# A change to a kernel

A Trainium2 kernel in raw Bass. Each change is traced through the code before it is run; then its result is given, and at the end why.

## The inputs

From the reference program:

~~~python
D_MODEL = 1024
BATCH = 1
SEQ = 512
DEPTH = 1
ATTN_HEADS = 8
ATTN_KV_HEADS = 2
ATTN_GROUP = ATTN_HEADS // ATTN_KV_HEADS
ATTN_HEAD_DIM = 64
ATTN_WIDTH = ATTN_HEADS * ATTN_HEAD_DIM
KV_WIDTH = ATTN_KV_HEADS * ATTN_HEAD_DIM
WINDOW = 128
ATTN_BLOCK = 128
HGRN_HEADS = 4
HGRN_DK = 128
HGRN_DV = 128
HGRN_WIDTH = HGRN_HEADS * HGRN_DK
HGRN_V_WIDTH = HGRN_HEADS * HGRN_DV
HGRN_CHUNK = 32
N_BRANCHES = 2
IN_WIDTH = ATTN_WIDTH + 2 * KV_WIDTH + 2 * HGRN_WIDTH + 2 * HGRN_V_WIDTH + N_BRANCHES * D_MODEL
PEER_HEADS = 8
PEER_N_KEYS = 128
PEER_N_EXPERTS = PEER_N_KEYS * PEER_N_KEYS
PEER_KEY_DIM = 128
PEER_TOPK = 16
PEER_TOKEN_BLOCK = 128
EPS = 1e-6
MASK_VALUE = -1e30
NSA_HEADS = 8
NSA_KV_GROUPS = 2
NSA_HPG = NSA_HEADS // NSA_KV_GROUPS
NSA_HEAD_DIM = 64
NSA_WIDTH = NSA_HEADS * NSA_HEAD_DIM
NSA_KV_WIDTH = NSA_KV_GROUPS * NSA_HEAD_DIM
CMP_BLOCK = 32
CMP_STRIDE = 16
CMP_HIDDEN = 128
SLC_BLOCK = 64
SLC_TOPK = 16
WINDOW_2 = 512
N_BRANCH = 3
MLA_HEADS = 8
def setup_inputs(seed=0):
    out = dict(first_inputs(seed))
    for name, value in second_inputs(seed + 1).items():
        if name != "x":
            out[name + "_2"] = value
    return out
def setup_inputs(seed=0):
    import zlib
    import numpy as np
    out = dict(_drawn_inputs(seed))
    spreads = {}
    factors = {'hgrn_lb_logits': 4.482,
     'hgrn_norm_g': 3.29,
     'norm_final_g': 2.875,
     'ada_b_2': 8.0,
     'norm_g_2': 8.0,
     'cmp_pos_2': 8.0,
     'cmp_k_w1_2': 6.258,
     'cmp_k_w2_2': 5.691,
     'q_norm_g_2': 8.0,
     'w_q_up_2': 2.933,
     'kv_norm_g_2': 8.0,
     'final_norm_g_2': 2.843}
    for name, (base, spread) in spreads.items():
        noise = np.random.default_rng([zlib.crc32(name.encode()), seed]).standard_normal(out[name].shape)
        drawn = base * np.exp(spread * noise) if base else spread * noise
        out[name] = __import__('jax').numpy.asarray(drawn.astype(out[name].dtype))
    for name, factor in factors.items():
        out[name] = (out[name] * factor).astype(out[name].dtype)
    return out
~~~

## The kernel

This version passes the check below. Parts that the changes do not touch are left out, as marked.

~~~python
from contextlib import ExitStack
import numpy as np
import concourse.bass as bass
from concourse import mybir
F32 = mybir.dt.float32
F32R = mybir.dt.float32r
BF16 = mybir.dt.bfloat16
I32 = mybir.dt.int32
U32 = mybir.dt.uint32
ALU = mybir.AluOpType
ACT = mybir.ActivationFunctionType
AX = mybir.AxisListType
P = 128
T = 512
NT = T // P
D = 1024
KD = D // P
HEADS = 8
NEG = -1e30
HG = 4
CHUNK = 32
EXP_N = 128
TOPK = 16
# ... lines 24 to 53 left out
def program(nc, io):
    top = ExitStack()
    def sb(stack, name, shape, dt=F32):
        return stack.enter_context(nc.sbuf_tensor(name, shape, dt))
# ... lines 58 to 60 left out
        used.update(s.num for s in out)
# ... lines 62 to 72 left out
    ps = top.enter_context(nc.psum_tensor("ps", [P, 8, 512], F32))
# ... lines 74 to 81 left out
    def cst(name):
        a, w = CST[name]
        return cf[:, a:a + w]
# ... lines 85 to 98 left out
    class Turner:
        def __init__(self):
            self.loaded = [top.enter_context(nc.semaphore(f"tn_loaded{k}")) for k in range(3)]
            self.stored = [top.enter_context(nc.semaphore(f"tn_stored{k}")) for k in range(3)]
            self.turned = top.enter_context(nc.semaphore("tn_turned"))
# ... lines 104 to 109 left out
        def load(self, sp):
            j, n = self.n_load, len(self.src) * self.unit
            if j - self.first >= n:
                sp.wait_ge(self.turned, j - n + self.unit)
# ... lines 114 to 119 left out
        def after(self, sp):
            j = self.n_store
            k = (j - self.first) // self.unit % len(self.dst)
            sp.wait_ge(self.turned, j + self.unit)
            rows = u_rows[j * EXP_N:(j + self.unit) * EXP_N]
            for q in range(4):
                sp.dma_start(rows[:, q * 256:(q + 1) * 256].rearrange("(b l) d -> l b d", l=32),
                             self.dst[k][32 * q:32 * q + 32].rearrange("l j b k d -> l (j b) (k d)")).then_inc(self.stored[k], 16)
# ... lines 128 to 135 left out
        def turn(self, v):
# ... lines 137 to 144 left out
            nc.vector.transpose(self.dst[b][:, x], self.src[a][:, x].rearrange("p k (b l) -> p b k l", b=4)).then_inc(self.turned, 1)
# ... lines 146 to 157 left out
    class Weights:
# ... lines 159 to 167 left out
        def make_hi(self, act, i):
            act.wait_ge(self.loaded[i % RING], 16 * (i // RING + 1))
            nc.scalar.activation(self.hi[:, i % 2], self.raw[:, i % RING], ACT.Copy).then_inc(self.hi_ready, 1)
        def make_lo(self, pool, i):
            pool.wait_ge(self.hi_ready, i + 1)
            nc.gpsimd.tensor_tensor(self.lo[:, i % 2], self.raw[:, i % RING], self.hi[:, i % 2].bitcast(F32),
                                    ALU.subtract).then_inc(self.lo_ready, 1)
    def norm_stage(name, src, kt, mean, gain, shift=None, dst_hi=None, dst_lo=None, dst=None, ahead=None, store=None, keep=None):
        with ExitStack() as st:
# ... lines 177 to 186 left out
            if ahead is not None or store is not None:
                @block.sync
                def _(sp):
# ... lines 190 to 193 left out
                    if store is not None:
                        for k in range(kt):
                            sp.wait_ge(y_ready, k + 1)
                            sp.dma_start(store[:, k], dst[:, k]).then_inc(stored, 16)
                        sp.wait_ge(stored, 16 * kt)
            @block.scalar
            def _(act):
# ... lines 201 to 208 left out
                nc.scalar.activation(rstd[:], ps[:, 0], ACT.Sqrt, bias=cst("eps")).then_inc(root_ready, 1)
                if dst is None:
                    for k in range(kt):
                        act.wait_ge(y_ready, k + 1)
                        nc.scalar.activation(both(dst_hi[:, k]), normed(k), ACT.Copy).then_inc(hi_ready, 1)
# ... lines 214 to 219 left out
            def _(v):
                step = Chain(v, dve)
                def make_lo(k):
                    nc.vector.tensor_tensor(both(dst_lo[:, k]), normed(k), both(dst_hi[:, k]).bitcast(F32), ALU.subtract).then_inc(lo_dve, 1)
# ... lines 224 to 243 left out
            if dst is None:
                @block.gpsimd
                def _(pool):
# ... lines 247 to 249 left out
                    for k in range(0, kt, 2):
                        pool.wait_ge(hi_ready, k + 1)
                        nc.gpsimd.tensor_tensor(both(dst_lo[:, k]), normed(k), both(dst_hi[:, k]).bitcast(F32),
                                                ALU.subtract).then_inc(lo_pool, 1)
# ... lines 254 to 350 left out
    def attention_stage(name, jobs, units, chunks=NT, turns=0):
# ... lines 352 to 354 left out
        with ExitStack() as st:
# ... lines 356 to 360 left out
            scores_ready, negmax_ready, exp_ready, prob_ready, turned, copied, pv_done, unit_out, dve, sinkexp = sems(
# ... lines 362 to 374 left out
            def _(pe):
                def pv(g):
# ... lines 377 to 380 left out
                    pe.wait_ge(copied, last_job[g] + 1)
# ... lines 382 to 386 left out
                for i in range(n + 4):
                    if i < n:
# ... lines 389 to 392 left out
                        bias = job["bias"]
# ... lines 394 to 399 left out
                    if i >= 3 and i - 3 < n:
# ... lines 401 to 403 left out
                        if j >= NPT:
                            pe.wait_ge(copied, j - NPT + 1)
# ... lines 406 to 408 left out
                        mm.then_inc(turned, 1)
# ... lines 410 to 414 left out
            def _(v):
# ... lines 416 to 428 left out
                for j in range(n + 4):
                    if j < n:
# ... lines 431 to 437 left out
                            chain(nc.vector.tensor_scalar(m[:, 1:2], m[:, 0:1], job["scale"], job["sink"], ALU.mult, ALU.max))
                            nc.vector.tensor_scalar(m[:, 1:2], m[:, 1:2], -1.0, None, ALU.mult).then_inc(negmax_ready, 1)
                        else:
                            nc.vector.tensor_scalar(m[:, 1:2], m[:, 0:1], -job["scale"], None, ALU.mult).then_inc(negmax_ready, 1)
# ... lines 442 to 450 left out
            def _(act):
                def copy(j):
                    job = jobs[j]
                    g = job["group"]
                    act.wait_ge(turned, j + 1)
# ... lines 456 to 459 left out
                    nc.scalar.activation(ptT[:, g % 2, c0:c0 + chunks, q * P:(q + 1) * P],
                                         ps[:, 3 + j % NPT, 0:chunks * P].rearrange("p (c q) -> p c q", c=chunks),
                                         ACT.Copy).then_inc(copied, 1)
                for j in range(n + 2):
                    if j < n:
                        job = jobs[j]
                        act.wait_ge(negmax_ready, j + 1)
                        if j >= NPB:
                            act.wait_ge(turned, j - NPB + 1)
# ... lines 469 to 471 left out
                        ins = nc.scalar.activation(prob[:, j % NPB, 0:job["n"]], ps[:, score_banks[j % NS], 0:job["n"]], ACT.Exp,
                                                   bias=nm, scale=job["scale"], accum_out=r[:, 0:1])
# ... lines 474 to 505 left out
        for i, (name, dst) in enumerate(panels):
# ... lines 507 to 535 left out
    def running_sum(_, chain):
        src, dst = bA, bB
        for s in (1, 2, 4, 8, 16):
# ... lines 539 to 542 left out
            src, dst = dst, src
# ... lines 544 to 567 left out
    turned, last_turn = with_turns([("v", vt[:])] + [(f"hv {i}", hv[:, i]) for i in range(4)], hg[:, 2:4])
# ... lines 569 to 598 left out
    with ExitStack() as st:
# ... lines 600 to 609 left out
        for g, h in enumerate(order):
            base, i = 64 * (h // 4), h % 4
            for b in range(NT):
# ... lines 613 to 616 left out
                jobs.append(dict(scores=[(qT[rows, i, b * P:(b + 1) * P], kT[rows, k0:k0 + nk], 0, nk)], n=nk,
                                 scale=0.125, bias=[(cb[:, a0:a0 + nk], 0, nk)], gate=None, sink=sinks[:, h:h + 1],
# ... lines 619 to 647 left out
    with ExitStack() as st:
        tok = sb(st, "kdec_tok", [P, HG, NT, P])
        NST = 8
# ... lines 651 to 653 left out
        S = dict(zip(names, sems(st, " ".join("hg_" + x for x in names))))
# ... lines 655 to 661 left out
        def _(act):
            for t in range(NT):
                act.wait_ge(S["turned"], t + 1)
                nc.scalar.activation(tok[:, :, t], ps[:, t % 2].rearrange("p (h d) -> p h d", h=HG), ACT.Copy).then_inc(S["tokc"], 1)
            for t in range(NT):
                act.wait_ge(S["o"], t + 1)
                nc.scalar.activation(hf[:, :, t * P:(t + 1) * P], ps[:, 6 + t % 2].rearrange("p (h s) -> p h s", h=HG),
                                     ACT.Copy).then_inc(S["oe"], 1)
        @block.vector
        def _(v):
# ... lines 672 to 674 left out
            for c in range(NC_):
# ... lines 676 to 684 left out
                if c < NC_ - 1:
# ... lines 686 to 688 left out
                    if (c + 1) % 4 == 0 and c + 1 >= NST:
                        v.wait_ge(S["o"], (c + 1 - NST) // 4 + 1)
# ... lines 691 to 701 left out
        def _(pe):
            for t in range(NT):
# ... lines 704 to 707 left out
                mm.then_inc(S["turned"], 1)
# ... lines 709 to 745 left out
    with ExitStack() as st:
# ... lines 747 to 750 left out
        S = dict(zip(names, sems(st, " ".join("hn_" + x for x in names))))
        block = st.enter_context(nc.Block())
        @block.scalar
        def _(act):
            nc.scalar.activation(sq[:], hf[:], ACT.Square).then_inc(S["sq"], 1)
            for h in range(HG):
# ... lines 757 to 759 left out
                nc.scalar.activation(rt[:, h % 2], ps[:, h], ACT.Sqrt, bias=cst("eps")).then_inc(S["root"], 1)
            for h in range(HG):
                act.wait_ge(S["y"], h + 1)
                nc.scalar.activation(y_hi[:, 4 + h], hg[:, h], ACT.Copy).then_inc(S["hi"], 1)
        @block.tensor
        def _(pe):
            pe.wait_ge(S["sq"], 1)
            for h in range(HG):
                nc.tensor.matmul(ps[:, h], cst("mean128"), sq[:, h], start=True, stop=True).then_inc(S["mean"], 1)
        @block.vector
        def _(v):
            step = Chain(v, S["dve"])
# ... lines 772 to 777 left out
            for h in range(HG):
                v.wait_ge(S["hi"], h + 1)
                nc.vector.tensor_tensor(y_lo[:, 4 + h], hg[:, h], y_hi[:, 4 + h].bitcast(F32), ALU.subtract).then_inc(S["lo"], 1)
# ... lines 781 to 783 left out
    with ExitStack() as st:
        ga = sb(st, "ga", [P, 2, T])
        gh = sb(st, "gh", [P, 2, T])
        part = sb(st, "part", [P, 2, T])
# ... lines 788 to 824 left out
    NPICK = HEADS * TOPK
    ND = 2
    TD = ND * P
    NG = NT - ND
    val = sb(pr, "val", [P, NT, HEADS, 2, TOPK])
    idx = sb(pr, "idx", [P, NT, HEADS, 2, TOPK], U32)
    rows_n2 = sb(pr, "rows_n2", [P, 2, KD, TD])
    expert = sb(pr, "expert", [P, NG, NPICK], U32)
    gate = sb(pr, "gate", [P, NT, HEADS, TOPK])
    i1T = sb(pr, "i1T", [P, TD])
    i2T = sb(pr, "i2T", [P, TD])
    gT = sb(pr, "gT", [P, TD])
# ... lines 837 to 851 left out
    with ExitStack() as stq:
# ... lines 853 to 866 left out
        def rank(i):
            return lambda bank, chain: top16(chain, NT, lambda t: bank[:, t * P:(t + 1) * P],
                                             lambda t: val[:, t, i // 2, i % 2], lambda t: idx[:, t, i // 2, i % 2], rest_q)
# ... lines 870 to 874 left out
        norm_stage("n2", xT, KD, cst("mean1024"), lambda k: vec("norm_ffn_g", k), dst_hi=act_hi, dst_lo=act_lo, ahead=weights, keep=rows_n2)
# ... lines 876 to 880 left out
        for kind, i in order:
# ... lines 882 to 884 left out
            else:
                specs.append(dict(kind="X", pe=scores(i), on="dve", evac=rank(i), after=[place["q", i]]))
        tsrc = sb(stq, "tsrc3", [P, 2, 2, KD, P])
        tdst = sb(stq, "tdst3", [P, 2, 2, 4, KD, 32])
        turner.begin([tsrc[:, k] for k in range(2)], [tdst[:, k] for k in range(2)], 2, T_PQ)
        panel_stage("pq", PAN["peerq"], with_side(specs, lambda u, s: 1 * (s["on"] == "dve")), weights=weights)
        with nc.Block() as block:
            @block.sync
            def _(sp):
                turner.drain(sp)
# ... lines 895 to 913 stand in the diff
            for n, w in names:
# ... lines 915 to 926 stand in the diff
            at += w
        w_rank = at - x0
        at = x0
        for n, w in (("stage", 2 * EXP_N * TS), ("rowm", 2 * TB * EXP_N), ("colm", 2 * TB * EXP_N)):
            size[n] = (at, w)
            at += w
        w_gates = at - x0
        at = x0
        for n, w in (("vd", RJ * D), ("gj", 2 * GB * TD), ("ulate", (NU - U_EARLY) * D), ("vlate", 4 * D)):
# ... lines 936 to 943 stand in the diff
            x = arena[:, a:a + w]
            return x if dt == F32 else x.bitcast(dt)
        hrows = cut("hrows").rearrange("p (t d) -> p t d", d=D)
        ud = cut("ud").rearrange("p (r k e) -> p r k e", r=RJ, e=P)
        junk = cut("junk", BF16).rearrange("p (x d) -> p x d", d=D)
        acc = cut("acc").rearrange("p (t d) -> p t d", d=D)
        park = cut("park").rearrange("p (r t) -> p r t", t=TD)
# ... lines 951 to 959 stand in the diff
        best = cut("best").rearrange("p (h k) -> p h k", h=HEADS)
        pos = cut("pos", U32).rearrange("p (h k) -> p h k", h=HEADS)
        posh = cut("posh", U32).rearrange("p (a h k) -> p a h k", a=2, h=HEADS)
        posx = cut("posx").rearrange("p (a n) -> p a n", a=4)
        posf = cut("posf").rearrange("p (a n) -> p a n", a=2)
        ptile = cut("ptile").rearrange("p (x a n) -> p x a n", x=2, a=2)
        turn_in = cut("turn_in").rearrange("p (a t n) -> p a t n", a=2, t=ND)
        stage = cut("stage").rearrange("p (b c t) -> p b c t", b=2, c=EXP_N)
        rowm = cut("rowm").rearrange("p (b x e) -> p b x e", b=2, x=TB)
        colm = cut("colm").rearrange("p (b x e) -> p b x e", b=2, x=TB)
        vd = cut("vd").rearrange("p (r d) -> p r d", r=RJ)
        gj = cut("gj").rearrange("p (r s c t) -> p r s c t", r=2, s=NST, c=GB)
        gates_m = gates.rearrange("c r t -> (c r t)")[0:NST * P * EXP_N * TS].rearrange("(s r c t) -> s r c t", s=NST, r=P, c=EXP_N)
        ada_w = cut("ada_w").rearrange("p (x i k e) -> p x i k e", x=2, i=4, k=KD)
        ada_row = cut("ada_row")[0:1].rearrange("p (x n) -> p x n", x=2)
        c_act = sb(st, "c_act", [P, KD])
        out_ab = cut("park")[:, 0:ND * D].rearrange("p (t d) -> p t d", d=D)
        gsum = sb(st, "gsum", [P, NT, HEADS])
# ... lines 978 to 984 stand in the diff
        stored = sems(st, "gx_stored0 gx_stored1")
        ada_loaded = sems(st, "gx_ada_loaded0 gx_ada_loaded1")
        u_landed = sems(st, " ".join(f"gx_u_landed{k}" for k in range(NU)))
        v_landed = sems(st, " ".join(f"gx_v_landed{k}" for k in range(NV)))
# ... lines 989 to 994 stand in the diff
        def _(sp):
            def load_u(j):
                if j >= RJ:
                    sp.wait_ge(S["h"], j - RJ + 1)
                sp.dma_start(ud[:, j % RJ], io["u"][j]).then_inc(ud_landed[j % RJ], 16)
            for j in range(RJ):
                load_u(j)
            for g in range(6):
                if g >= 2:
# ... lines 1004 to 1012 stand in the diff
                sp.wait_ge(stored[b], 16 * NST // 2)
            for j in range(EXP_N):
                if j % GB == 0:
                    b = j // GB
                    if b >= 2:
                        sp.wait_ge(S["w"], (b - 1) * GB)
                    sp.dma_start(gj[:, b % 2], gates_m[:, :, j:j + GB].rearrange("s r c t -> r s (c t)")).then_inc(gj_landed[b % 2], 16)
                if j >= RJ:
                    sp.wait_ge(S["out"], j - RJ + 1)
                sp.dma_start(vd[:, j % RJ], io["v"][j]).then_inc(vd_landed[j % RJ], 16)
                if j + NPK < EXP_N:
                    load_u(j + NPK)
        @block.gpsimd
        def _(pool):
            def fetch(dst, table, n, landed):
                t, k = divmod(n, NPICK)
                nc.gpsimd.indirect_dma_start(
                    out=dst, out_offset=None, in_=table,
                    in_offset=bass.IndirectOffsetOnAxis(ap=expert[:, t, k:k + 1], axis=0)).then_inc(landed, 16)
            def fetch_u(n):
                if n % NPICK == 0:
                    pool.wait_ge(S["expert"], n // NPICK + 1)
                if n == U_EARLY:
                    for b in range(2):
                        pool.wait_ge(stored[b], 16 * NST // 2)
                if n >= NU:
                    pool.wait_ge(S["dot"], n - NU + 1)
                fetch(u_slot[n % NU], u_rows, n, u_landed[n % NU])
            def fetch_v(n):
                if n == 0:
                    pool.wait_ge(S["hrows"], NG)
                if n >= NV:
                    pool.wait_ge(S["pv"], n - NV + 1)
                fetch(v_slot[n % NV], v_rows, n, v_landed[n % NV])
            for n in range(U_EARLY):
                fetch_u(n)
                if n >= LAG:
                    fetch_v(n - LAG)
            for n in range(U_EARLY, NP_ + LAG):
                if n < NP_:
                    fetch_u(n)
                fetch_v(n - LAG)
        @block.vector
        def _(v):
# ... lines 1057 to 1063 stand in the diff
                                                  val[:, t, :, 0, a0:a1].unsqueeze(3).broadcast_to(shape),
                                                  val[:, t, :, 1, 0:nb].unsqueeze(2).broadcast_to(shape), ALU.add)
                step(ins)
                step(top16(step, HEADS, lambda h: cand[:, h], lambda h: best[:, h], lambda h: pos[:, h], rest))
                nc.vector.tensor_tensor(gate[:, t], best, best[:, :, 0:1].broadcast_to([P, HEADS, TOPK]),
                                        ALU.subtract).then_inc(S["shifted"], 1)
                nc.vector.tensor_scalar(posh[:, 0], pos, 4, None, ALU.logical_shift_right)
                nc.vector.tensor_copy(posx[:, 2], pos.rearrange("p h k -> p (h k)"))
                step(nc.vector.tensor_scalar(posh[:, 1], pos, 2, None, ALU.logical_shift_right))
                step(nc.vector.tensor_copy(posx[:, 0:2], posh.rearrange("p a h k -> p a (h k)")))
                step(nc.vector.tensor_scalar(posx[:, 1], posx[:, 1], 12.0, None, ALU.subtract))
                step(nc.vector.tensor_tensor(posf[:, 0], posx[:, 0], posx[:, 1], ALU.max))
                step(nc.vector.tensor_scalar(posx[:, 3], posf[:, 0], 4.0, 48.0, ALU.mult, ALU.add))
# ... lines 1077 to 1091 stand in the diff
                step(nc.vector.tensor_reduce(gsum[:, t], gate[:, t], AX.X, ALU.add))
# ... lines 1093 to 1102 stand in the diff
                    step(ins)
                    nc.vector.scalar_tensor_tensor(out=expert[:, t - ND], in0=ptile[:, x % 2, 1], scalar=float(EXP_N), in1=ptile[:, x % 2, 0],
                                                   op0=ALU.mult, op1=ALU.add).then_inc(S["expert"], 1)
            for x in range(NT):
                rank(x)
                if x:
                    finish(x - 1)
            finish(NT - 1)
            a, b = VEC["ada_b"][0], VEC["norm_g_2"][0]
            v.wait_ge(S["ada_columns"], 6)
            step(nc.vector.tensor_tensor(mod[:], ps[:, 7, 0:24], vecs[:, a:a + 24], ALU.add))
            step(nc.vector.tensor_scalar(gain2[:], mod[:, 8:16], 1.0, None, ALU.add))
# ... lines 1115 to 1131 stand in the diff
            def weigh_panel(j):
                v.wait_ge(S["dgelu"], j + 1)
                b = j // GB
                v.wait_ge(gj_landed[b % 2], 16 * (b // 2 + 1))
                w = park[:, j % NPK].rearrange("p (s t) -> p s t", s=NST)
                nc.vector.tensor_tensor(w, w, gj[:, b % 2, :, j % GB], ALU.mult).then_inc(S["w"], 1)
            def dot(n):
                g, x = divmod(n, G)
                if n == 0:
                    v.wait_ge(S["hrows"], NG)
                if x == 0 and g >= 2:
                    v.wait_ge(S["gelu"], g - 1)
                v.wait_ge(u_landed[n % NU], 16 * (n // NU + 1))
                if n >= 2:
                    v.wait_ge(S["dot"], n - 1)
                nc.vector.tensor_tensor_reduce(out=junk[:, n % 2], in0=u_slot[n % NU], in1=hrows[:, n // NPICK], scale=1.0, scalar=0.0,
                                               op0=ALU.mult, op1=ALU.add, accum_out=dots[:, g % 2, x:x + 1]).then_inc(S["dot"], 1)
            def weigh(g):
                t, k = ND + g // PERT, G * (g % PERT)
# ... lines 1151 to 1155 left out
            def add_row(n):
                t, k = divmod(n, NPICK)
                g, x = divmod(n, G)
                v.wait_ge(S["weight"], g + 1)
                v.wait_ge(v_landed[n % NV], 16 * (n // NV + 1))
                row, by, out = v_slot[n % NV], wt[:, g % 3, x:x + 1], acc[:, t]
                if k == 0:
                    nc.vector.tensor_scalar(out, row, by, None, ALU.mult).then_inc(S["pv"], 1)
                else:
                    v.wait_ge(S["pv"], n)
                    nc.vector.scalar_tensor_tensor(out=out, in0=row, scalar=by, in1=out, op0=ALU.mult, op1=ALU.add).then_inc(S["pv"], 1)
            def add(x):
                t = (ND, 0, 1, ND + 1)[x]
                v.wait_ge(S["oturn"], x + 1)
                for c in range(2):
                    dst = xT[:, 4 * c:4 * c + 4, t * P:(t + 1) * P]
# ... lines 1172 to 1174 left out
            for g in range(EXP_N + 2):
# ... lines 1176 to 1184 left out
                if g == PERT + 8:
                    add(0)
            for x in range(1, NT):
                add(x)
        @block.scalar
        def _(act):
            for t in range(NG):
                act.wait_ge(S["hturn"], t + 1)
                for c in range(2):
                    ins = nc.scalar.activation(hrows[:, t].rearrange("p (q k l) -> p k q l", q=4, l=32)[:, 4 * c:4 * c + 4],
                                               ps[:, 4 + 2 * t + c].rearrange("p (k q l) -> p k q l", k=4, l=32), ACT.Copy)
                ins.then_inc(S["hrows"], 1)
            def gate_exp(x):
                t = ORD[x]
                act.wait_ge(S["shifted"], x + 1)
                nc.scalar.activation(gate[:, t], gate[:, t], ACT.Exp).then_inc(S["expd"], 1)
            a = VEC["c"][0]
            nc.scalar.activation(c_act[:], vecs[:, a:a + KD], ACT.Silu).then_inc(S["c_act"], 1)
            for g in range(6):
# ... lines 1204 to 1206 left out
                nc.scalar.activation(ada_row[:, g % 2], ps[0:1, 2 + g % 2], ACT.Copy).then_inc(S["ada_copied"], 1)
                if g in (2, 5):
                    gate_exp(0 if g == 2 else 1)
            def panel(j):
                act.wait_ge(S["h"], j + 1)
                if j == 0:
                    act.wait_ge(S["ada_columns"], 6)
# ... lines 1214 to 1230 stand in the diff
                    act.wait_ge(S["weight"], j - 1)
                nc.scalar.activation(ge[:, j % 2], dots[:, j % 2], ACT.Gelu).then_inc(S["gelu"], 1)
                if j + NPK < EXP_N:
                    panel(j + NPK)
            act.wait_ge(S["out"], EXP_N)
            for t in range(ND):
                for c in range(2):
                    ins = nc.scalar.activation(out_ab[:, t, c * T:(c + 1) * T], ps[:, 4 + 2 * t + c], ACT.Copy)
                ins.then_inc(S["osum"], 1)
        @block.tensor
        def _(pe):
            for t in range(NG):
                for m in range(KD):
# ... lines 1244 to 1256 stand in the diff
                if j == 0:
                    pe.wait_ge(S["copied_t"], 1)
                for t in range(ND):
                    for c in range(2):
                        mm = nc.tensor.matmul(ps[:, 4 + 2 * t + c], park[:, j % NPK, t * P:(t + 1) * P], vd[:, j % RJ, c * T:(c + 1) * T],
                                              start=j == 0, stop=j == EXP_N - 1)
                mm.then_inc(S["out"], 1)
            def turn(a, src):
                for t in range(ND):
                    mm = nc.tensor.transpose(ps[:, 4 + a, t * P:(t + 1) * P], src(t), ident)
                return mm
            def turn_out(x):
                t = (ND, 0, 1, ND + 1)[x]
                if x >= 2:
                    pe.wait_ge(S["oadd"], x - 1)
                if t < ND:
                    pe.wait_ge(S["osum"], t + 1)
                    if x == 1:
                        pe.wait_ge(S["dgelu"], EXP_N)
                else:
                    pe.wait_ge(S["pv"], (t - ND + 1) * NPICK)
                src = out_ab[:, t] if t < ND else acc[:, t - ND]
# ... lines 1279 to 1281 left out
            pe.wait_ge(S["hrows"], NG)
            pe.wait_ge(S["c_act"], 1)
            def columns(g):
                pe.wait_ge(S["ada_copied"], g + 1)
                for i in range(4):
                    mm = nc.tensor.matmul(ps[:, 7, 4 * g + i:4 * g + i + 1], ada_row[:, g % 2, i * P:(i + 1) * P], ident[0:1, 0:1],
                                          start=True, stop=True)
                mm.then_inc(S["ada_columns"], 1)
            for g in range(6):
                pe.wait_ge(ada_loaded[g % 2], 64 * (g // 2 + 1))
                if g >= 2:
                    pe.wait_ge(S["ada_copied"], g - 1)
                for k in range(KD):
                    mm = nc.tensor.matmul(ps[0:1, 2 + g % 2], c_act[:, k:k + 1], ada_w[:, g % 2, :, k], start=k == 0, stop=k == KD - 1)
                mm.then_inc(S["ada_rows"], 1)
# ... lines 1297 to 1303 stand in the diff
            turn(1, lambda t: turn_in[:, 1, t])
            pe.wait_ge(S["gates"], ND + 1)
            turn(2, lambda t: gate[:, t].rearrange("p h k -> p (h k)")).then_inc(S["turned"], 1)
# ... lines 1307 to 1317 stand in the diff
                if j + NPK < EXP_N:
                    hidden(j + NPK)
                if j == PERT + 6:
                    turn_out(0)
            for x in range(1, NT):
                turn_out(x)
    pr.close()
# ... lines 1325 to 1330 left out
    norm_stage("nf", xT, KD, cst("mean1024"), lambda k: vec("norm_final_g", k), dst=xT)
# ... lines 1332 to 1342 left out
    with ExitStack() as st:
# ... lines 1344 to 1416 left out
        def hidden(bank, chain):
            for a in range(2):
                ins = nc.scalar.activation(hid[:, a, :, 0:NCMP], bank[:, a * 64:a * 64 + 2 * NCMP].rearrange("p (g n) -> p g n", g=2), ACT.Silu)
            return ins
# ... lines 1421 to 1450 left out
        def cmp_normed(_, chain):
# ... lines 1452 to 1454 left out
            gates = glt[:, :, 0:24].rearrange("p q (h b) -> p q h b", b=3)[:, :, :, 0]
# ... lines 1456 to 1534 left out
    with ExitStack() as st:
# ... lines 1536 to 1539 left out
        with nc.Block() as block:
# ... lines 1541 to 1549 left out
            def _(pe):
                pe.wait_ge(ld, 32)
                def rotate(h):
# ... lines 1553 to 1555 left out
                    nc.tensor.matmul(ps[64:96, 6 + h % 2], cst("rot32")[64:96], qm[64:96, h], start=True, stop=True).then_inc(rt, 1)
# ... lines 1557 to 1573 left out
            def _(act):
                for h in range(HEADS):
                    act.wait_ge(qp, h + 1)
                    nc.scalar.activation(qm[0:96, h], ps[0:96, h % 2], ACT.Copy).then_inc(qe, 1)
                    act.wait_ge(kp, h + 1)
                    nc.scalar.activation(km[0:64, h], ps[0:64, 2 + h % 2], ACT.Copy).then_inc(ke, 1)
                for t in range(NT):
                    act.wait_ge(vp, t + 1)
                    nc.scalar.activation(vm[:, t], ps[:, 4 + t % 2], ACT.Copy).then_inc(ve, 1)
            @block.vector
            def _(v):
                step = Chain(v, dve)
                r = slice(64, 96)
                for h in range(HEADS):
# ... lines 1588 to 1590 left out
                    nc.vector.tensor_tensor(qm[r, h], qm[r, h], tmp[r, h % 2], ALU.add).then_inc(ap, 1)
# ... lines 1592 to 1594 left out
    def causal_job(lhs, rhs, q, scale, gate, group):
        nk = (q + 1) * P
        return dict(scores=[(lhs[..., q * P:(q + 1) * P], rhs[..., 0:nk], 0, nk)], n=nk, scale=scale,
                    bias=[(causal, q * P, nk)], gate=gate, sink=None, group=group, query=q, chunk0=0)
# ... lines 1599 to 1644 left out
def host_constants():
# ... lines 1646 to 1689 left out
    bias = np.where(mask > 0, 0, NEG)
# ... lines 1691 to 1697 left out
def lay_out(a):
# ... lines 1699 to 1703 left out
    part = [w[:, o[i]:o[i + 1]] for i in range(9)]
# ... lines 1705 to 1713 left out
    part = [w[:, o[i]:o[i + 1]] for i in range(13)]
# ... lines 1715 to 1749 left out
def build(nc, shapes, stop=""):
    io = {"stop": stop}
    for name, (shape, dt) in shapes.items():
        io[name] = nc.dram_tensor("in_" + name, shape, dt, kind="ExternalInput").ap()
    io["out"] = nc.dram_tensor("out_0", [P, KD, T], F32, kind="ExternalOutput").ap()
    io["gates"] = nc.dram_tensor("gates", [EXP_N, P, T], F32, kind="Internal").ap()
# ... lines 1756 to 1764 left out
~~~

## The check

Each version is built for the chip and then run in the instruction-level simulator with its race detector on. The run must end, and the outputs must be finite and agree with the reference within bounds. A version can fail by a data race, a semaphore race, a deadlock, NaN or inf, wrong values, a read of memory that it has not written, or a refusal by the build. The simulator fills memory that was never written with NaN and refuses most reads of bytes that still belong to an earlier tile.

## Change 1, to the kernel above

~~~diff
--- before.py
+++ after.py
@@ -895,19 +895,21 @@
     acts.close()
     gates = io["gates"]
     with ExitStack() as st:
-        NU, NV = 6, 10
-        U_EARLY, V_EARLY = 4, 2
+        NU, U_EARLY = 8, 6
         LAG = 2
         G = 2
         NP_ = NG * NPICK
         PERT = NPICK // G
         RJ = 3
         GB = 4
-        NPK = 47
+        NPK_A, NPK_B = 18, 8
+        NPK = NPK_A + NPK_B
         TB, TS = 4, 32
         NSTEP, PER, NST = TD // TB, TS // TB, TD // TS
+        BETWEEN, PART = NSTEP // NPK_B, 2
         ORD = list(range(ND, ND + 1)) + list(range(ND)) + list(range(ND + 1, NT))
         NCAND = 4 * TOPK + 4 * (TOPK - 4)
+        STRIDE = 8.0 * EXP_N
         size = {}
         def layout(names):
             at = 0
@@ -915,12 +917,12 @@
                 size[n] = (at, w)
                 at += w
             return at
-        W_FIX = layout([("hrows", NG * D), ("ud", RJ * D), ("junk", D), ("acc", NG * D), ("urow", U_EARLY * D),
-                        ("park", NPK * TD), ("turn_in", 2 * ND * NPICK)])
+        W_FIX = layout([("hrows", NG * D), ("ud", RJ * D), ("urow", U_EARLY * D),
+                        ("vrow", 2 * D), ("junk", D), ("acc", NG * D), ("park", NPK * TD), ("turn_in", 2 * ND * NPICK)])
         top_of = {}
         x0 = W_FIX
         at = x0
-        for n, w in (("onehot", 2 * 2 * HEADS * TOPK * TOPK), ("idf", 2 * HEADS * 2 * TOPK), ("rest", HEADS * NCAND), ("cand", HEADS * NCAND),
+        for n, w in (("far", 2 * 2 * HEADS * TOPK * TOPK), ("idf", 2 * HEADS * 2 * TOPK), ("rest", HEADS * NCAND), ("cand", HEADS * NCAND),
                      ("best", HEADS * TOPK), ("pos", HEADS * TOPK), ("posh", 2 * HEADS * TOPK), ("posx", 4 * HEADS * TOPK),
                      ("posf", 2 * HEADS * TOPK), ("ptile", 2 * 2 * NPICK)):
             size[n] = (at, w)
@@ -936,8 +938,8 @@
             size[n] = (at, w)
             at += w
         w_late = at - x0
-        size["ada_w"] = (size["park"][0], 8 * D)
-        size["ada_row"] = (size["park"][0] + 8 * D, 2 * T)
+        size["ada_w"] = (size["junk"][0], 8 * D)
+        size["ada_row"] = (size["junk"][0] + 8 * D, 2 * T)
         arena = sb(st, "arena", [P, x0 + max(w_rank, w_gates, w_late)])
         def cut(name, dt=F32):
             a, w = size[name]
@@ -951,9 +953,10 @@
         u_slot = [cut("urow")[:, k * D:(k + 1) * D] for k in range(U_EARLY)]
         u_slot += [cut("ulate")[:, k * D:(k + 1) * D] for k in range(NU - U_EARLY)]
         v_slot = [rows_n2[:, 1, 4 * k:4 * k + 4].rearrange("p k t -> p (k t)") for k in range(2)]
+        v_slot += [cut("vrow")[:, k * D:(k + 1) * D] for k in range(2)]
         v_slot += [cut("vlate")[:, k * D:(k + 1) * D] for k in range(4)]
         NV = len(v_slot)
-        onehot = cut("onehot").rearrange("p (x a h k j) -> p x a h k j", x=2, a=2, h=HEADS, k=TOPK)
+        far = cut("far").rearrange("p (x a h k j) -> p x a h k j", x=2, a=2, h=HEADS, k=TOPK)
         idf = cut("idf").rearrange("p (x h a k) -> p x h a k", x=2, h=HEADS, a=2)
         rest = cut("rest").rearrange("p (h c) -> p h c", h=HEADS)
         cand = cut("cand").rearrange("p (h c) -> p h c", h=HEADS)
@@ -978,7 +981,7 @@
         dots = sb(st, "dots", [P, 2, G])
         ge = sb(st, "ge", [P, 2, G])
         wt = sb(st, "wt", [P, 3, G])
-        names = ("eq shifted expd gates expert picked turned copied_t dve rowhot colhot built copied "
+        names = ("shifted expd gates expert picked turned copied_t dve rowhot colhot gap marked built copied "
                  "hturn hrows dot gelu weight pv h dgelu w out osum oturn oadd "
                  "c_act ada_rows ada_copied ada_columns")
         S = dict(zip(names.split(), sems(st, " ".join("gx_" + x for x in names.split()))))
@@ -989,6 +992,9 @@
         ud_landed = sems(st, " ".join(f"gx_ud_landed{k}" for k in range(RJ)))
         vd_landed = sems(st, " ".join(f"gx_vd_landed{k}" for k in range(RJ)))
         gj_landed = sems(st, " ".join(f"gx_gj_landed{k}" for k in range(2)))
+        iota = cst("iota")
+        gap = sb(st, "gap", [P, 2, TB // 2, EXP_N])
+        ngT = sb(st, "ngT", [P, TD])
         block = st.enter_context(nc.Block())
         v_rows = io["v"].rearrange("c r d -> (c r) d")
         @block.sync
@@ -1004,9 +1010,11 @@
                     sp.wait_ge(S["ada_rows"], g - 1)
                 for i in range(4):
                     sp.dma_start(ada_w[:, g % 2, i], io["panels"][PAN["ada"] + 4 * g + i]).then_inc(ada_loaded[g % 2], 16)
-            for j in range(RJ, NPK):
+            for j in range(RJ, NPK_A + RJ):
                 load_u(j)
             for s in range(NST):
+                for j in range(NPK_A + RJ + s * NPK_B // NST, min(NPK, NPK_A + RJ + (s + 1) * NPK_B // NST)):
+                    load_u(j)
                 sp.wait_ge(S["copied"], (s + 1) * PER)
                 sp.dma_start(gates_m[s], stage[:, s % 2]).then_inc(stored[s % 2], 16)
             for b in range(2):
@@ -1057,7 +1065,10 @@
             step = Chain(v, S["dve"])
             def rank(x):
                 t = ORD[x]
-                nc.vector.tensor_copy(idf[:, x % 2], idx[:, t])
+                step(nc.vector.tensor_copy(idf[:, x % 2], idx[:, t]))
+                nc.vector.scalar_tensor_tensor(out=idf[:, x % 2].rearrange("p h a k -> p (h a) k"),
+                                               in0=cst("iota16").unsqueeze(1).broadcast_to([P, 2 * HEADS, TOPK]), scalar=STRIDE,
+                                               in1=idf[:, x % 2].rearrange("p h a k -> p (h a) k"), op0=ALU.mult, op1=ALU.add)
                 for a0, a1, nb, at in ((0, 4, TOPK, 0), (4, TOPK, 4, 4 * TOPK)):
                     shape = [P, HEADS, a1 - a0, nb]
                     ins = nc.vector.tensor_tensor(cand[:, :, at:at + (a1 - a0) * nb].rearrange("p h (a b) -> p h a b", b=nb),
@@ -1077,15 +1088,12 @@
                 step(nc.vector.scalar_tensor_tensor(out=posx[:, 3], in0=posf[:, 0], scalar=16.0, in1=posx[:, 3],
                                                     op0=ALU.mult, op1=ALU.min))
                 step(nc.vector.tensor_tensor(posf[:, 1], posx[:, 2], posx[:, 3], ALU.subtract))
+                step(nc.vector.tensor_scalar(posf[:], posf[:], STRIDE, None, ALU.mult))
                 for a in range(2):
-                    ins = nc.vector.tensor_tensor(onehot[:, x % 2, a].rearrange("p h k j -> p (h k) j"),
-                                                  posf[:, a].unsqueeze(2).broadcast_to([P, HEADS * TOPK, TOPK]),
-                                                  cst("iota16").unsqueeze(1).broadcast_to([P, HEADS * TOPK, TOPK]), ALU.is_equal)
+                    ins = nc.vector.tensor_tensor(far[:, x % 2, a], idf[:, x % 2, :, a].unsqueeze(2).broadcast_to([P, HEADS, TOPK, TOPK]),
+                                                  posf[:, a].rearrange("p (h k) -> p h k", h=HEADS).unsqueeze(3).broadcast_to(
+                                                      [P, HEADS, TOPK, TOPK]), ALU.subtract)
                 step(ins)
-                for a in range(2):
-                    ins = nc.vector.tensor_tensor(onehot[:, x % 2, a], onehot[:, x % 2, a],
-                                                  idf[:, x % 2, :, a].unsqueeze(2).broadcast_to([P, HEADS, TOPK, TOPK]), ALU.mult)
-                ins.then_inc(S["eq"], 1)
             def finish(x):
                 t = ORD[x]
                 v.wait_ge(S["expd"], x + 1)
@@ -1093,10 +1101,10 @@
                 step(nc.vector.reciprocal(gsum[:, t], gsum[:, t]))
                 nc.vector.tensor_tensor(gate[:, t], gate[:, t], gsum[:, t].unsqueeze(2).broadcast_to([P, HEADS, TOPK]),
                                         ALU.mult).then_inc(S["gates"], 1)
-                v.wait_ge(S["eq"], x + 1)
                 for a in range(2):
                     dst = turn_in[:, a, t] if t < ND else ptile[:, x % 2, a]
-                    ins = nc.vector.tensor_reduce(dst, onehot[:, x % 2, a].rearrange("p h k j -> p (h k) j"), AX.X, ALU.add)
+                    ins = nc.vector.tensor_reduce(dst, far[:, x % 2, a].rearrange("p h k j -> p (h k) j"), AX.X, ALU.min,
+                                                  apply_absolute_value=True)
                 if t < ND:
                     ins.then_inc(S["picked"], 1)
                 else:
@@ -1115,17 +1123,17 @@
             nc.vector.tensor_tensor(gain2[:], gain2[:], vecs[:, b:b + KD], ALU.mult)
             v.wait_ge(S["turned"], 1)
             for a, dst in enumerate((i1T, i2T, gT)):
-                ins = nc.vector.tensor_copy(dst[:], ps[:, 4 + a, 0:TD])
+                nc.vector.tensor_copy(dst[:], ps[:, 4 + a, 0:TD])
+            ins = nc.vector.tensor_scalar(ngT[:], ps[:, 6, 0:TD], -1.0, None, ALU.mult)
             ins.then_inc(S["copied_t"], 1)
             v.wait_ge(S["copied_t"], 1)
-            iota = cst("iota")
             for n in range(NSTEP):
                 if n >= 2:
                     v.wait_ge(S["built"], n - 1)
                 s = slice(n * TB, (n + 1) * TB)
                 nc.vector.tensor_tensor(rowm[:, n % 2], iota.unsqueeze(1).broadcast_to([P, TB, EXP_N]),
                                         i1T[:, s].unsqueeze(2).broadcast_to([P, TB, EXP_N]), ALU.is_equal).then_inc(S["rowhot"], 1)
-                for x in range(TB):
+                for x in range(TB // 2):
                     c = n * TB + x
                     ins = nc.vector.tensor_scalar(colm[:, n % 2, x], iota, i2T[:, c:c + 1], gT[:, c:c + 1], ALU.is_equal, ALU.mult)
                 ins.then_inc(S["colhot"], 1)
@@ -1214,17 +1222,37 @@
                 if j >= NPK:
                     act.wait_ge(S["out"], j - NPK + 1)
                 nc.scalar.activation(park[:, j % NPK], ps[:, j % 2, 0:TD], ACT.Gelu).then_inc(S["dgelu"], 1)
-            for j in range(NPK):
+            for j in range(NPK_A):
                 panel(j)
                 if j in (5, 13):
                     gate_exp(2 if j == 5 else 3)
+            def mark(n):
+                for x in range(TB // 2):
+                    c = n * TB + TB // 2 + x
+                    ins = nc.scalar.activation(gap[:, n % 2, x], iota, ACT.Abs, bias=i2T[:, c:c + 1], scale=-1.0)
+                ins.then_inc(S["gap"], 1)
+                act.wait_ge(S["gap"], n + 1)
+                if n >= 2:
+                    act.wait_ge(S["built"], n - 1)
+                for x in range(TB // 2):
+                    c = n * TB + TB // 2 + x
+                    ins = nc.scalar.activation(colm[:, n % 2, TB // 2 + x], gap[:, n % 2, x], ACT.Relu, bias=gT[:, c:c + 1],
+                                               scale=ngT[:, c:c + 1])
+                ins.then_inc(S["marked"], 1)
+            act.wait_ge(S["copied_t"], 1)
+            mark(0)
             for n in range(NSTEP):
+                if n + 1 < NSTEP:
+                    mark(n + 1)
                 act.wait_ge(S["built"], n + 1)
                 s = n // PER
                 if n % PER == 0 and s >= 2:
                     act.wait_ge(stored[s % 2], 16 * (s // 2))
-                nc.scalar.activation(stage[:, s % 2, :, n % PER * TB:(n % PER + 1) * TB].rearrange("p c t -> p t c"),
-                                     ps[:, 2 + n % 2].rearrange("p (t c) -> p t c", t=TB), ACT.Copy).then_inc(S["copied"], 1)
+                nc.scalar.activation(stage[:, s % 2, :, n % PER * TB:(n % PER + 1) * TB],
+                                     ps[:, 2 + n % 2].rearrange("p (t c) -> p c t", t=TB), ACT.Copy).then_inc(S["copied"], 1)
+                if n % BETWEEN == 0 and n:
+                    panel(NPK_A + n // BETWEEN - 1)
+            panel(NPK - 1)
             for j in range(EXP_N):
                 act.wait_ge(S["dot"], G * (j + 1))
                 if j >= 2:
@@ -1244,13 +1272,15 @@
                     mm = nc.tensor.transpose(ps[:, 4 + 2 * t + m // 4, (m % 4) * P:(m % 4 + 1) * P],
                                              rows_n2[:, 1, m, t * P:(t + 1) * P], ident)
                 mm.then_inc(S["hturn"], 1)
-            def hidden(j):
-                pe.wait_ge(ud_landed[j % RJ], 16 * (j // RJ + 1))
-                if j >= 2:
-                    pe.wait_ge(S["dgelu"], j - 1)
-                for k in range(KD):
+            def hidden(j, part=range(KD)):
+                if part[0] == 0:
+                    pe.wait_ge(ud_landed[j % RJ], 16 * (j // RJ + 1))
+                    if j >= 2:
+                        pe.wait_ge(S["dgelu"], j - 1)
+                for k in part:
                     mm = nc.tensor.matmul(ps[:, j % 2, 0:TD], ud[:, j % RJ, k], rows_n2[:, 0, k], start=k == 0, stop=k == KD - 1)
-                mm.then_inc(S["h"], 1)
+                if part[-1] == KD - 1:
+                    mm.then_inc(S["h"], 1)
             def outputs(j):
                 pe.wait_ge(S["w"], j + 1)
                 pe.wait_ge(vd_landed[j % RJ], 16 * (j // RJ + 1))
@@ -1297,7 +1327,7 @@
                 if g:
                     columns(g - 1)
             columns(5)
-            for j in range(NPK):
+            for j in range(NPK_A):
                 hidden(j)
             pe.wait_ge(S["picked"], ND)
             turn(0, lambda t: turn_in[:, 0, t])
@@ -1307,11 +1337,15 @@
             for n in range(NSTEP):
                 pe.wait_ge(S["rowhot"], n + 1)
                 pe.wait_ge(S["colhot"], n + 1)
+                pe.wait_ge(S["marked"], n + 1)
                 if n >= 2:
                     pe.wait_ge(S["copied"], n - 1)
                 for x in range(TB):
                     mm = nc.tensor.matmul(ps[:, 2 + n % 2, x * P:(x + 1) * P], rowm[:, n % 2, x], colm[:, n % 2, x], start=True, stop=True)
                 mm.then_inc(S["built"], 1)
+                if n % PART == PART - 1:
+                    k = KD // (BETWEEN // PART) * (n % BETWEEN // PART)
+                    hidden(NPK_A + n // BETWEEN, range(k, k + KD // (BETWEEN // PART)))
             pe.wait_ge(S["copied"], NSTEP)
             for j in range(EXP_N):
                 outputs(j)
~~~

### Trace

1. Hunks in order.
 - Constants: NU 8, U_EARLY 6, NPK 18+8=26 (was 47), BETWEEN=64/8=8, PART=2, STRIDE=1024.
 - `layout`: `urow` grows to 6D, `vrow` 2D is new, `junk` and `acc` move, `park` shrinks. `onehot` becomes `far`.
 - `ada_w` and `ada_row` now start at `junk`.
 - `v_slot` gains two `vrow` slots.
 - Semaphores: `eq` out, `gap` and `marked` in.
 - New tensors `gap` [P,2,2,128] and `ngT` [P,256].
 - SP: `load_u` is split, partly inside the store loop.
 - `rank`/`finish`: selection by min of absolute value instead of one-hot.
 - Vector builds `ngT` and only half of `colm`.
 - ACT gets `mark(n)`, a transposed copy view, and panels 18..24 inside the gate loop, with 25 after it.
 - PE: `hidden` is divided into parts, put between gate steps in banks 0/1.

2. Space. Fixed part before: 2+3+1+2+4+11.75+0.5 = 24.25D; after: 2+3+6+2+1+2+6.5+0.5 = 23D. The variable part: `w_rank` is 12288 words both times, `w_late` 3+2+2+4 = 11D, `w_gates` 10D. So the arena loses 1.25D = 5120 B. New tensors add 2048 + 1024 = 3072 B. Net 2048 B less, so space closes.

3. Aliasing of `ada_w`. It spans 8D from `junk`, and `ada_row` 1D after: `junk` 1D, `acc` 2D and 6D of `park`, that is slots 0..23. Who writes there before the ada matmuls end? Park slots are written by `panel`, whose first call has `act.wait_ge(S["ada_columns"], 6)`. `junk` and `acc` are written by the vector engine after its own `v.wait_ge(S["ada_columns"], 6)`. `columns(5)` follows the row matmuls. `urow`, `vrow` and `ud` lie before `junk`. Closed.

4. Early gathers. `fetch_u(0..5)` fill `urow`; `fetch_v(n - LAG)` for n = 2..5 fills v slots 0..3: two in `rows_n2[:, 1]` after `S["hrows"]`, two in `vrow`. At n=6 `fetch_u(6)` waits for both `stored` and only then touches `ulate`; `fetch_v(4)` follows it into `vlate`. NV = len(v_slot) = 8 is set before `v_landed` is made. Reuse: u slot n waits dot n-7, v slot n waits pv n-7, both naming the reader of the same slot. Closed.

5. Selection arithmetic. `idf` becomes 1024·j + idx; `far` is 1024·(j−pos) + idx. At j = pos this is idx in 0..127; elsewhere the absolute value is at least 1024−127 = 897. The minimum of the absolute value is idx, exact in fp32. `posf` is scaled after `posf[:, 1]` is computed, under `step`. Are orders kept? The copy into `idf` is stepped before the in-place multiply-add; that one is followed by the candidate adds and `step(ins)`. The `far` subtracts end in `step(ins)`, so the `eq` wait can go with its increment. `far[x % 2]` is rewritten by `rank(x)` after `finish(x-2)`, with steps between. View shapes: `idf` [P,8,1→16,16], `posf` [P,8,16,1→16], output [P,8,16,16]; these agree. The absolute value has to be taken before the min; the Trainium skill does not say how `apply_absolute_value` behaves, and its name supports that reading.

6. `mark(n)`. `gap` = |i2 − c|, then relu(g − g·gap): g at gap 0, exactly 0 at gap 1, clipped negative beyond, since a softmax gate is not negative. Bias and scale are fp32 [P,1] SBUF operands, which the Trainium skill's ScalarE page allows; it also lists relu and abs as filler in every table set. `ngT`, `gT` and `i2T` are written before `copied_t`, and ACT waits `S["copied_t"]` ≥ 1 before `mark(0)`. RAW on `gap`: `act.wait_ge(S["gap"], n + 1)`.

7. Is `gap[:, n % 2]` overwritten while the relu of n−2 reads it? The Abs stands before the `built` wait. `mark(n+1)` is issued in loop n, after loop n−1 waited `built` ≥ n. `built` n needs PE past `S["marked"]` ≥ n, the relus of `mark(n-1)`, which is the slot's last reader. For n+1 = 2 that is `built` 1 and `marked` 1. Closed by `act.wait_ge(S["built"], n + 1)`. `colm` at n waits `built` ≥ n−1, that is the matmuls of n−2. The vector writes halves 0..1, ACT halves 2..3, and PE waits for `colhot` and `marked` both.

8. Does `colm` still overlap rank buffers? Offsets 9216..10239 lie over `rest` and `cand`, which the vector finished before `copied_t`. `stage` lies over `far`; ACT writes it after `built`, which needs `rowhot`, issued by the vector after the reductions. The vector's `step` chain and `copied_t` order them. Closed.

9. Parts of `hidden`. n=1,3,5,7 give k=0,2,4,6 for panel 18; `h` reaches 19 at n=7. n=57..63 handles panel 25. Interleaved gate matmuls use banks 2/3, so `start` at k=0 clears only bank 0 or 1, as the PSUM page of the Trainium skill gives the zero region. First part waits: `ud_landed` and dgelu ≥ j−1. ACT runs panel 18 at n=8, 24 at n=56, 25 after the loop. `hidden(20)` at PE n=17 needs dgelu 19, panel 18, which ACT runs at n=8. No bank is rewritten while it is read.

10. Deadlock test. SP before the loop loads to j=20, needing `h` 18, which the first 18 panels give. s=0: `load_u(21)` waits `h` 19 (PE n=7), then `copied` 8. s=1: `load_u(22)` waits `h` 20 (PE n=15). s=4: `load_u(25)` waits `h` 23 (n=39); s=5..7 have empty ranges. ACT n=16 wants the store of s=0, n=24 that of s=1, n=48 that of s=4: all come from earlier PE steps. `hidden(21)` at n=25 finds its load from s=0. ACT loop n needs `built` n+1, PE needs `marked` n+1 (issued in loop n−1) and `copied` n−1. The last `gate_exp` is at j=13 < 18, ahead of `copied_t`. No cycle.

11. Main loop with NPK 26. `load_u(j+26)` waits `h` j+24, `hidden(j+23)`, which PE issues after `outputs(j-3)`; SP has waited `out` j−2 there. `panel(j+26)` waits `out` j+1 for its park slot; `outputs(j)` needs `w` j+1 from a panel already done. The vector's loop order (1176 to 1184) is left out; the ring is shorter, and every printed wait refers to earlier indices. Nothing found.

12. Copy view. `"p (t c) -> p c t"` into `stage[..., c, 4 t]` names the same elements as the former permutation. Addresses are only strided. Closed.

13. Weighing. No fault was found. The riskiest new access is the Abs write into `gap` ahead of its `built` wait; the previous trip's `act.wait_ge(S["built"], n + 1)` orders it. The remaining doubts are the absolute-value reduction's support and the unprinted vector loop. The forecast is a pass.

Verdict before the run: it passes the check (chance of passing: 84 in 100).

### Result

The version passed the check. It also gave the right result on a Trainium2 chip.

## Why change 1 passed

A near version failed with a data race:

~~~text
RaceCondition: Single-core race (core 0)
WRITE(arena) without proper synchronization with prior op WRITE(arena) that updates gx_ada_loaded1 to 64, but this WRITE only waited on gx_ada_loaded1 >= 0. The prior op is SDMA packets on HWDGE queue of SP (qSPDynamicHW) engines 0,1,2,3,4,5,6,7,8,9,10,11,12,13,14,15 (#481 on engine 0).
Prior Instruction I-5993 :  SP DMACopy out=[dt.float32@arena_set+23552:[[35840, 128], [1, 1024]]] in=[dt.float32@in_panels_set+10092544:[[1024, 128], [1, 1024]]] queue=qSPDynamicHW mode=Copy oob_is_err=True cce_op=AluOpType.bypass single_packet=False ant_dge_precooked=True  update:S[gx_ada_loaded1]+=16
[cut]
~~~

From that version to this one:

~~~diff
--- before.py
+++ after.py
@@ -918,6 +918,6 @@
                 at += w
             return at
-        W_FIX = layout([("hrows", NG * D), ("ud", RJ * D), ("junk", D), ("acc", NG * D), ("urow", U_EARLY * D),
-                        ("vrow", 2 * D), ("park", NPK * TD), ("turn_in", 2 * ND * NPICK)])
+        W_FIX = layout([("hrows", NG * D), ("ud", RJ * D), ("urow", U_EARLY * D),
+                        ("vrow", 2 * D), ("junk", D), ("acc", NG * D), ("park", NPK * TD), ("turn_in", 2 * ND * NPICK)])
         top_of = {}
         x0 = W_FIX
@@ -939,6 +939,6 @@
             at += w
         w_late = at - x0
-        size["ada_w"] = (size["park"][0], 8 * D)
-        size["ada_row"] = (size["park"][0] + 8 * D, 2 * T)
+        size["ada_w"] = (size["junk"][0], 8 * D)
+        size["ada_row"] = (size["junk"][0] + 8 * D, 2 * T)
         arena = sb(st, "arena", [P, x0 + max(w_rank, w_gates, w_late)])
         def cut(name, dt=F32):
~~~

The easiest place to break is the scratch space shared by `ada_w` and `ada_row`, which together take 9D words while `park` shrank to 26·256 words = 6.5D.

In the near version `park` starts at 16D, so `ada_w` would cover 16D to 24D and `ada_row` 24D to 25D. `park` and `turn_in` end at x0 = 23D, where `far` begins. The message fits exactly: offset 23552 = 23·1024, `gx_ada_loaded1` reaching 64, hence the fourth load of g = 1 (16D + 4D + 3D). The second write is cut off; it is likely the `far` subtract in `rank(0)`, since `rank` shows no wait on the ada loads.

Here `size["ada_w"] = (size["junk"][0], 8 * D)` starts at 13D after the reordering, so the scratch ends at 22D: `junk` 1D, `acc` 2D, `park` 6D. `turn_in` begins at 22.5D and stays clear. Writers of those bytes come after `ada_columns` 6, in `panel` on ACT and by `v.wait_ge(S["ada_columns"], 6)` on the vector engine. In the kernel before the change `park` was 11.75D and held all 9D.

The rule comes from the code's layout and the message: aliased regions need a wait between an SP DMA into one and a later engine write to the other.

The trace in hindsight. The forecast was right. Step 3 decided it: 1D, 2D and 6D of `park` (slots 0..23) recount correctly, and both `ada_columns` waits stand where it says. It did not say outright that the span ends at 22D, short of `turn_in` at 22.5D, but its slot count implies that. Step 13 ranked the `gap` write as riskiest, whereas the near version broke on the ada scratch that step 3 had closed. Step 5 rested on a guess about `apply_absolute_value`, which the result settles in favour of absolute value before min. Step 11 left the unprinted vector loop open; the pass, on simulator and chip, shows no fault there.

To carry over. When a region that lends its bytes to scratch is shrunk, recompute the scratch's start and end offsets against every neighbour in the layout. Then find, for each region it covers, the wait that holds back that region's first writer.
